# A change to a kernel

A Trainium2 kernel in Tile. Each change is traced through the code before it is run; then its result is given, and at the end why.

## The inputs

From the reference program:

~~~python
D_MODEL = 1024
BATCH = 1
SEQ = 256
DEPTH = 2
CONV_CH = 512
CONV_K = 31
DA_HEADS = 4
DA_SUB = 64
DA_QK = 2 * DA_SUB
DA_V = 128
ROT_DIM = DA_SUB // 4
ROPE_THETA = 500000.0
Q_BLOCK = 128
HG_HEADS = 4
HG_DK = 128
HG_DV = 128
HG_CHUNK = 32
MIX_WIDTH = 512
N_BRANCH = 3
N_GROUPS = 4
EXPERTS_PER_GROUP = 8
N_EXPERTS = N_GROUPS * EXPERTS_PER_GROUP
TOP_K = 2
D_EXPERT = 512
DN_ALPHA = (2 * DEPTH) ** 0.25
DN_BETA = (8 * DEPTH) ** -0.25
LN_EPS = 1e-5
SPLIT_SIZES = (
    2 * CONV_CH,
    DA_HEADS * DA_QK,
    DA_HEADS * DA_QK,
    DA_HEADS * DA_V,
    HG_HEADS * HG_DK,
    HG_HEADS * HG_DK,
    HG_HEADS * HG_DV,
    HG_HEADS * HG_DV,
    N_BRANCH * D_MODEL,
)
IN_COLS = sum(SPLIT_SIZES)
SPLIT_IDX = tuple(int(v) for v in np.cumsum(SPLIT_SIZES)[:-1])
kernel_name = "hybrid_conv_diffattn_hgrn2_hiermoe_deepnorm"
_drawn_inputs = setup_inputs
def setup_inputs(seed: int = 0) -> dict:
    key = jax.random.key(seed)
    ks = jax.random.split(key, 26)
    f32 = jnp.float32
    nrm = lambda k, shape, scale: jax.random.normal(k, shape, f32) * scale
    L, D = DEPTH, D_MODEL
    start = jax.random.randint(ks[1], (BATCH,), 0, 4096, dtype=jnp.int32)
    positions = (start[:, None] + jnp.arange(SEQ, dtype=jnp.int32)[None, :]).astype(jnp.int32)
    return {
        "x": jax.random.normal(ks[0], (BATCH, SEQ, D), f32),
        "positions": positions,
        "w_in": nrm(ks[2], (L, D, IN_COLS), D ** -0.5),
        "conv_w": nrm(ks[3], (L, CONV_K, CONV_CH), CONV_K ** -0.5),
        "conv_b": nrm(ks[4], (L, CONV_CH), 0.02),
        "conv_ln_g": 1.0 + nrm(ks[5], (L, CONV_CH), 0.02),
        "conv_ln_b": nrm(ks[6], (L, CONV_CH), 0.02),
        "da_lambda": nrm(ks[7], (L, 4, DA_SUB), 0.1),
        "da_norm_g": 1.0 + nrm(ks[8], (L, DA_V), 0.02),
        "hg_lb": nrm(ks[9], (L, HG_HEADS * HG_DK), 0.5),
        "hg_norm_g": 1.0 + nrm(ks[10], (L, HG_DV), 0.02),
        "w_branch": nrm(ks[11], (L, N_BRANCH, MIX_WIDTH, D), MIX_WIDTH ** -0.5),
        "b_gate": nrm(ks[12], (L, N_BRANCH, D), 0.02),
        "w_out": nrm(ks[13], (L, D, D), D ** -0.5 * DN_BETA),
        "ln1_g": 1.0 + nrm(ks[14], (L, D), 0.02),
        "ln1_b": nrm(ks[15], (L, D), 0.02),
        "router_group": nrm(ks[16], (L, D, N_GROUPS), D ** -0.5),
        "router_group_b": nrm(ks[17], (L, N_GROUPS), 0.01),
        "router_expert": nrm(ks[18], (L, N_GROUPS, D, EXPERTS_PER_GROUP), D ** -0.5),
        "router_expert_b": nrm(ks[19], (L, N_GROUPS, EXPERTS_PER_GROUP), 0.01),
        "exp_w1": nrm(ks[20], (L, N_EXPERTS, D, D_EXPERT), D ** -0.5),
        "exp_w3": nrm(ks[21], (L, N_EXPERTS, D, D_EXPERT), D ** -0.5),
        "exp_w2": nrm(ks[22], (L, N_EXPERTS, D_EXPERT, D), D_EXPERT ** -0.5 * DN_BETA),
        "ln2_g": 1.0 + nrm(ks[23], (L, D), 0.02),
        "ln2_b": nrm(ks[24], (L, D), 0.02),
    }
def setup_inputs(seed=0):
    import zlib
    import numpy as np
    out = dict(_drawn_inputs(seed))
    spreads = {}
    factors = {'conv_b': 5.856,
     'conv_ln_g': 21.78,
     'conv_ln_b': 21.997,
     'da_norm_g': 24.305,
     'hg_lb': 6.954,
     'hg_norm_g': 23.929,
     'b_gate': 8.0,
     'router_group_b': 29.434,
     'router_expert_b': 6.412}
    for name, (base, spread) in spreads.items():
        noise = np.random.default_rng([zlib.crc32(name.encode()), seed]).standard_normal(out[name].shape)
        drawn = base * np.exp(spread * noise) if base else spread * noise
        out[name] = __import__('jax').numpy.asarray(drawn.astype(out[name].dtype))
    for name, factor in factors.items():
        out[name] = (out[name] * factor).astype(out[name].dtype)
    return out
~~~

## The kernel

This version passes the check below. Parts that the changes do not touch are left out, as marked.

~~~python
import math
from contextlib import ExitStack, nullcontext
import numpy as np
import concourse.bass as bass
import concourse.tile as tile
from concourse import mybir
from concourse._compat import with_exitstack
F32 = mybir.dt.float32
F32R = mybir.dt.float32r
BF16 = mybir.dt.bfloat16
I32 = mybir.dt.int32
U32 = mybir.dt.uint32
AF = mybir.ActivationFunctionType
OP = mybir.AluOpType
AX = mybir.AxisListType
ENG = mybir.EngineType
PSUM = bass.MemoryType.PSUM
DEPTH = 2
NE = 32
STATIC = 4
GROUPS = [(8, 9), (10, 11), (12, 13), (0, 15), (14, 16, 17), (1, 18), (2, 19), (3, 20), (4, 27), (5, 26), (6, 25),
          (7, 21, 22), (23, 24)]
ORDER = [r for g in GROUPS for r in g]
def width(e):
    if e < STATIC:
        return 2
    r = ORDER[e - STATIC]
    return 3 if r < 7 else 2 if r < 15 else 1
FIRST = np.cumsum([0] + [width(e) for e in range(NE)]).tolist()
NB = 4 * (len(GROUPS) + STATIC // 2)
NS = NB - 2 * STATIC
OWNER = [e for e in range(NE) for _ in range(width(e))]
ALPHA = (2 * DEPTH) ** 0.25
EPS = 1e-5
KC = 31
RING_A = 5
RING_B = 8
RING_C = 5
RING_D = 3
RING_ORDER = "BBBBBBBBCCCCCAAAAADDD"
CONV_LOW = 1500
SPLIT_HIGH = 500
OUT_HIGH = 40
X1_HIGH = 200
W2_LOW = 0
SORT_LOW = 0
BEHIND = 7
RT_HIGH = 100
HG_LOW = -300
CV_LOW = 300
AT_LOW = 300
SHARE = (1, 2, 3)
SHARES = [1] * 15
CM = [0, 1, 5, 6, 9, 10, 11, 12, 13, 14]
TM = [2, 3, 4, 7, 8]
INV_FREQ = [1.0, 0.1939227432012558, 0.03760603070259094, 0.007292664609849453,
            0.0014142135623842478, 0.00027424818836152554, 5.3182957344688475e-05,
            1.0313385246263351e-05]
C_W, C_B, C_LG, C_LB, C_N = 0, 124, 128, 132, 136
G_B, G_LN, G_N = 0, 24, 56
F_UP = 363 + 32 + 2 * 52
R_LAM, R_DAG, R_HGG, R_RB = 0, 256, 384, 512
R_N = 548
def spill(e):
    return e < STATIC or 512 // (ORDER[e - STATIC] + 1) > 32 * width(e)
def _ranks():
    e = np.arange(NE)
    key = np.stack([np.where(e < STATIC, 0.0, 32.0), np.where(e < STATIC, 1.0e6, 0.0) - e])
    hold = [32 * width(i) if spill(i) else 1000 for i in e]
    own = [ORDER[i - STATIC] + STATIC for i in OWNER[2 * STATIC:]] + [-1] * (NB - len(OWNER))
    base = [32 * (b - FIRST[i]) for b, i in enumerate(OWNER)][2 * STATIC:] + [0] * (NB - len(OWNER))
    rows = np.concatenate([e[:STATIC], np.array(ORDER) + STATIC, key[0], key[1], hold, own, base])
    cols = np.zeros((128, 3))
    cols[:NE] = np.stack([e, key[0], key[1]], axis=1)
    return np.concatenate([np.broadcast_to(rows[None, :], (128, len(rows))), cols], axis=1)
def _lay(inputs):
    g = {k: np.asarray(v) for k, v in inputs.items()}
    L = DEPTH
# ... lines 79 to 90 left out
    def chan(v, n):
        return v.reshape(L, n, 128).transpose(0, 2, 1)
# ... lines 93 to 107 left out
    sums, masks = [], []
# ... lines 109 to 126 left out
NAMES = ("x", "xT", "pos", "w_cm", "w_tm", "w_br", "w_out", "w1", "w3", "w2", "conv", "chan", "hg_lb", "lnp",
         "rows", "wr", "c_sum", "c_lev", "c_f")
def bc(ap, shape):
    return ap.to_broadcast(shape)
def rowbc(ap_row, n):
    return bass.AP(tensor=ap_row.tensor, offset=ap_row.offset, ap=[[0, 128], [1, n]])
@with_exitstack
def kernel_body(ctx: ExitStack, tc: tile.TileContext, *aps, layers=DEPTH, experts=NE, dbg=None):
    nc = tc.nc
    A = dict(zip(NAMES, aps))
    out = aps[len(NAMES)]
    V, S, T, G = nc.vector, nc.scalar, nc.tensor, nc.gpsimd
    def probe(name, ap):
        if dbg is not None and name in dbg:
            nc.gpsimd.dma_start(dbg[name], ap)
    cp = ctx.enter_context(tc.tile_pool(name="const", bufs=1))
    ring_a = ctx.enter_context(tc.tile_pool(name="ring_a", bufs=RING_A))
    sm = ctx.enter_context(tc.tile_pool(name="small", bufs=2))
    lc = ctx.enter_context(tc.tile_pool(name="lc", bufs=1))
    behind = [None]
    def wload(src, first=None):
        src = src.rearrange("p a b -> p (a b)")
        ps = []
        for i in range(2):
            w = first
            if i > 0 or first is None:
                w = ring_a.tile([128, 2048], F32, name="wa")
                behind[0] = nc.sync.dma_start(w, src[:, 2048 * i:2048 * i + 2048])
            ps.append(w)
        return ps
    x = cp.tile([128, 2, 1024], F32, name="x")
    cf = cp.tile([128, F_UP], F32, name="cf")
    ident = cf[:, 0:128]
# ... lines 160 to 166 left out
    spread = cp.tile([128, 128], F32, name="spread")
    which = cp.tile([128, 4], F32, name="which")
    cub = cp.tile([128, 2, 128], BF16, name="cub")
    upperb, onesb = cub[:, 0, :], cub[:, 1, :]
    cos = cp.tile([128, 2, 8], F32, name="cos")
    sin = cp.tile([128, 2, 8], F32, name="sin")
    lbA = cp.tile([128, 4], F32, name="lbA")
    lbC = cp.tile([128, 4], F32, name="lbC")
    lbM = cp.tile([128, 4], F32, name="lbM")
    posi = cp.tile([128, 2], I32, name="posi")
    hlb = cp.tile([128, DEPTH, 4], F32, name="hlb")
    def rsqrt(dst, v, n, pool):
        ve = pool.tile([128, n], F32, name=f"rv{n}", bufs=2)
        V.tensor_scalar(ve, v, EPS, None, op0=OP.add)
        ti = pool.tile([128, n], I32, name=f"ri{n}", bufs=2)
        V.tensor_scalar(ti, ve.bitcast(I32), 1, None, op0=OP.logical_shift_right)
        y = pool.tile([128, n], F32, name=f"ry{n}", bufs=2)
        V.tensor_scalar(y.bitcast(I32), ti, -1, 0x5F3759DF, op0=OP.mult, op1=OP.add)
        for it in range(2):
            w = pool.tile([128, n], F32, name=f"rw{n}", bufs=2)
            u = pool.tile([128, n], F32, name=f"ru{n}", bufs=2)
# ... lines 188 to 197 left out
            y2 = pool.tile([128, n], F32, name=f"ry{n}", bufs=2)
# ... lines 199 to 205 left out
    def tables(rp):
        MAGIC = 12582912.0
        sh = [128, 2, 8]
        posf = rp.tile([128, 2], F32, name="posf")
        V.tensor_copy(posf, posi)
        ang = rp.tile(sh, F32, name="ang")
        V.tensor_tensor(ang, bc(posf.unsqueeze(2), sh), bc(cf[:, None, 192:200], sh), op=OP.mult)
        n = rp.tile(sh, F32, name="n")
# ... lines 214 to 216 left out
        nh = rp.tile(sh, F32, name="nh")
# ... lines 218 to 221 left out
        nl = rp.tile(sh, F32, name="nl")
# ... lines 223 to 230 left out
        for p in parts:
            for nn in (nh, nl):
                r2 = rp.tile(sh, F32, name="r2", bufs=2)
# ... lines 234 to 236 left out
        rc = rp.tile(sh, F32, name="rc")
        V.tensor_scalar(rc, r, -lim, lim, op0=OP.max, op1=OP.min)
        S.activation(sin, rc, AF.Sin)
        hs = rp.tile(sh, F32, name="hs")
        S.activation(hs, rc, AF.Sin, scale=0.5)
# ... lines 242 to 245 left out
        mx = rp.tile([128, 4], F32, name="mx")
        V.tensor_max(mx, hlb[:, 0, :], hlb[:, 1, :])
        e0 = rp.tile([128, 2, 4], F32, name="e0")
        V.tensor_sub(e0, hlb, bc(mx[:, None, :], [128, 2, 4]))
        S.activation(e0, e0, AF.Exp)
        sm_ = rp.tile([128, 4], F32, name="sm_")
# ... lines 252 to 254 left out
        lbv = rp.tile([128, 4], F32, name="lbv")
# ... lines 256 to 258 left out
        for src, dst in ((lbv, lbA), (lbM, lbC)):
            z = rp.tile([128, 4], F32, name="z", bufs=2)
            V.tensor_scalar(z, src, 0.0, -1.0e30, op0=OP.is_le, op1=OP.mult)
            c = rp.tile([128, 4], F32, name="c", bufs=2)
# ... lines 263 to 265 left out
    def ln_stats(st, tb, half):
        V.bn_stats(st[:, tb, half, :], x[:, tb, 512 * half:512 * half + 512])
    def ln_scales(st, tb):
        mv = sm.tile([128, 2], F32, name=f"lnmv{tb}")
        V.bn_aggr(mv, st[:, tb])
        rs = sm.tile([128, 1], F32, name=f"lnrs{tb}")
        rsqrt(rs, mv[:, 1:2], 1, sm)
        return mv[:, 0:1], rs
    def normalize(tb, mean, rs, eng):
        if eng is S:
            nm = sm.tile([128, 1], F32, name="nm")
            V.scalar_tensor_tensor(nm, mean, -1.0, rs, op0=OP.mult, op1=OP.mult)
        for h in range(2):
            xv = x[:, tb, 512 * h:512 * h + 512]
            if eng is S:
                S.activation(xv, xv, AF.Identity, bias=nm, scale=rs)
            else:
                V.tensor_scalar(xv, xv, mean, rs, op0=OP.subtract, op1=OP.mult)
    def affine(dst, g, b, eng, scale=1.0):
        for tb in range(2):
            for c in (slice(0, 512), slice(512, 1024)):
                eng.tensor_mul(dst[:, tb, c], x[:, tb, c], g[:, 0, c])
                eng.tensor_add(dst[:, tb, c], dst[:, tb, c], b[:, 0, c])
                if scale != 1.0:
                    eng.tensor_scalar(dst[:, tb, c], dst[:, tb, c], scale, None, op0=OP.mult)
    def split(hi, lo, src):
        S.copy(hi, src)
        V.tensor_sub(lo, src, hi)
    for l in range(layers):
        lin = 0.8 - 0.6 * math.exp(-0.3 * l)
        if l > 0:
            lnc = lc.tile([128, 32], F32, name="lnc")
            nc.sync.dma_start(lnc, A["chan"][l - 1][:, G_LN:G_LN + 32])
        ch = lc.tile([128, G_N], F32, name="ch")
        lam = lc.tile([128, 1], F32, name="lam")
        wsum = lc.tile([128, 72], F32, name="wsum")
        left = ExitStack()
        right = ExitStack()
        sp = left.enter_context(tc.tile_pool(name="sp", bufs=4, reuse_waits="tile"))
        xp = left.enter_context(tc.tile_pool(name="xp", bufs=1, reuse_waits="tile"))
        pmm = left.enter_context(tc.tile_pool(name="pmm", bufs=2, space=PSUM, reuse_waits="tile"))
        p1 = left.enter_context(tc.tile_pool(name="p1", bufs=3, space=PSUM, reuse_waits="tile"))
        wk = right.enter_context(tc.tile_pool(name="wk", bufs=1, side="right", reuse_waits="tile"))
        def T4(shape, dt=F32):
            return wk.tile(shape, dt, name="t4", bufs=3)
        def P1(shape):
            return p1.tile(shape, F32, name="p1")
        def PC(shape):
            return p1.tile(shape, F32, name="pc", bufs=1)
        xh = xp.tile([128, 8, 256], F32R, name="xh")
        xl = xp.tile([128, 8, 256], F32R, name="xl")
        wr = xp.tile([128, 8, 36], F32, name="wr")
        row = wk.tile([128, R_N], F32, name="row")
        first = None
        if l == 0:
            src = A["w_cm"][0, CM.index(1)].rearrange("p a b -> p (a b)")
            first = ring_a.tile([128, 2048], F32, name="wa")
# ... lines 323 to 348 left out
        def wsplit(wv, dst=None, high=SPLIT_HIGH):
            if dst is None:
                hi = sp.tile([128, 512], F32R, name="whi")
                lo = sp.tile([128, 512], F32R, name="wlo")
            else:
                hi, lo = dst
            npiece[0] += 1
            with tc.high_priority(offset=high if npiece[0] > 4 else 0):
                S.copy(hi, wv)
                (V if npiece[0] > 4 * l and npiece[0] % 4 < share[0] else G).tensor_sub(lo, wv, hi)
            return hi, lo
        def mm3(ps, a, b, first, last):
            (ah, al), (bh, bl) = a, b
            T.matmul(ps, ah, bh, start=first, stop=False)
            T.matmul(ps, ah, bl, start=False, stop=False)
            T.matmul(ps, al, bh, start=False, stop=last)
        def chunk_cm(c):
# ... lines 366 to 368 left out
            ps = pmm.tile([128, 4, 256], F32, name="mm")
# ... lines 370 to 380 left out
        def mm_tm(ps, wp, k, tb, ah, al):
            tt = slice(128 * tb, 128 * tb + 128)
            mm3(ps, (ah[:, k, tt], al[:, k, tt]), wp, k == 0, k == 7)
        def chunk_tm(src, ah, al, high=SPLIT_HIGH, c=None):
            if c is not None:
                share[0] = SHARES[c]
            w = wload(src)
            ps = pmm.tile([128, 2, 512], F32, name="mm")
            for k in range(8):
                o = 512 * (k % 4)
                wp = wsplit(w[k // 4][:, o:o + 512], high=high)
                for tb in range(2):
                    mm_tm(ps[:, tb, :], wp, k, tb, ah, al)
            return ps
# ... lines 395 to 397 left out
            def matmul(*a, **k):
                with tc.high_priority(offset=-low[0]):
                    T.matmul(*a, **k)
            @staticmethod
            def transpose(*a, **k):
                with tc.high_priority(offset=-low[0]):
                    T.transpose(*a, **k)
        yT = [xp.tile([128, 4, 256], F32, name=f"yT{n}") for n in range(3)]
        yl = xp.tile([128, 4, 256], F32R, name="yl")
        merged = xp.tile([128, 8, 256], F32, name="merged")
        def rms_rsqrt(po):
            ssq = wk.tile([128, 4], F32, name="ssq", bufs=2)
            scr = T4([128, 4, 128])
            for h in range(4):
                S.activation(scr[:, h, :], po[:, h, :], AF.Square, accum_out=ssq[:, h:h + 1])
            V.tensor_scalar(ssq, ssq, 1.0 / 128, None, op0=OP.mult)
            rs = wk.tile([128, 4], F32, name="rs4", bufs=2)
            rsqrt(rs, ssq, 4, wk)
            return rs
        def to_yT(n, y, tb):
            pt = P1([128, 4, 128])
            for h in range(4):
                T.transpose(pt[:, h, :], y[:, h, :], ident)
            S.copy(yT[n][:, :, 128 * tb:128 * tb + 128], pt)
        cw = wk.tile([128, C_N], F32, name="cw")
        nc.sync.dma_start(cw, A["conv"][l])
        V.tensor_scalar(cw[:, C_W:C_W + 4 * KC], cw[:, C_W:C_W + 4 * KC], 0.5, None, op0=OP.mult)
        u = wk.tile([128, 4, 286], F32, name="u")
        G.memset(u[:, :, 0:30], 0.0)
        yc = wk.tile([128, 4, 256], F32, name="yc")
# ... lines 428 to 447 left out
        A4 = wk.tile([128, 4, 1024], F32, name="A4")
# ... lines 449 to 452 left out
        S.activation(ab, ab, AF.Exp, scale=-1.0)
        S.activation(ab, ab, AF.Ln, bias=1.0)
# ... lines 455 to 474 left out
        lth = wk.tile([128, 2, 512], F32R, name="v")
# ... lines 476 to 484 left out
        masks = wk.tile([128, 256], F32, name="masks")
# ... lines 486 to 496 left out
        T.matmul(pw, ones, ws, start=True, stop=True)
        V.tensor_copy(wsum[:, 0:36], pw[:, 0:36])
        V.tensor_add(wsum[:, 36:72], pw[:, 36:72], row[:, R_RB:R_RB + 36])
        csum = wk.tile([128, 1152], F32R, name="csum")
        clev = wk.tile([128, 7, 128], F32, name="clev")
        cst = wk.tile([128, 1152], F32, name="E", bufs=2)
# ... lines 503 to 508 left out
        if l == 0:
            nc.sync.dma_start(posi, A["pos"])
            nc.sync.dma_start(hlb, A["hg_lb"])
            upper = wk.tile([128, 128], F32, name="ytok")
# ... lines 513 to 520 left out
        S.activation(th, pq, AF.Tanh, scale=0.5)
# ... lines 522 to 524 left out
        if l == 0:
            nc.sync.dma_start(x, A["x"].rearrange("b p d -> p b d"))
            with tc.tile_pool(name="rot", bufs=1, side="right") as rp:
                tables(rp)
        S.copy(vh, pi)
        pg = chunk_tm(A["w_tm"][l, TM.index(8)], xh, xl, c=8)
        S.activation(sg, pg, AF.Tanh, scale=0.5)
        V.scalar_tensor_tensor(sg, sg, 1.0, pg, op0=OP.add, op1=OP.mult)
        sgv = A4[:, 2, :].rearrange("p (a v) -> p a v", v=128)
        V.scalar_tensor_tensor(sgv, sgv, 0.5, bc(row[:, None, R_HGG:R_HGG + 128], [128, 8, 128]), op0=OP.mult, op1=OP.mult)
        att = [wk.tile([128, 4, 128], F32, name=f"att{tb}") for tb in range(2)]
# ... lines 536 to 541 left out
        def half_of(t, lv, s):
            t = t.rearrange("p h (n s i) -> p h n s i", s=2, i=64 >> lv)[:, :, :, s, :]
            return t[:, :, 0, :] if lv == 0 else t[:, :, :, 0] if lv == 6 else t
        ax = None
        for part in (1, 0):
            E = []
            for tb in range(2):
                ts = slice(128 * tb, 128 * tb + 128)
                et = wk.tile([128, 4, 512], F32, name="E", bufs=2)
# ... lines 551 to 588 left out
        for tb in range(2):
# ... lines 590 to 596 left out
            y = wk.tile([128, 4, 128], F32, name="ytok")
# ... lines 598 to 612 left out
        vv = wk.tile([128, 2], F32, name="cvv", bufs=2)
        V.tensor_scalar(vv, pv, 1.0 / 512, None, op0=OP.mult)
        rs = wk.tile([128, 2], F32, name="crs", bufs=2)
# ... lines 616 to 623 left out
        S.activation(sq, yc, AF.Tanh, scale=0.5)
# ... lines 625 to 627 left out
        lms = wk.tile([128, 2], F32, name="lms", bufs=2)
        lmt = wk.tile([128, 64], F32, name="ytok")
# ... lines 630 to 635 left out
        V.tensor_scalar(lam, lam, float(np.float32(lin)), None, op0=OP.add)
        A4 = wk.tile([128, 4, 1024], F32, name="A4")
        qkt = wk.tile([128, 2, 2, 512], F32, name="qk")
        qk = [qkt[:, i] for i in range(2)]
        qkT = [A4[:, i, :].rearrange("p (h t) -> p h t", h=4) for i in range(2)]
        for i, c in enumerate((2, 3)):
# ... lines 642 to 646 left out
            m1, m2 = (wk.tile([128, 2, 8, 8], F32, name=n_) for n_ in ("m1", "m2"))
# ... lines 648 to 663 left out
        va = wk.tile([128, 2, 512], F32, name="va")
        S.copy(va, pva)
        for tb in range(2):
            nk = 128 * (tb + 1)
            po = P1([128, 4, 128])
            for half in range(2):
                pr = wk.tile([128, 2, 2, nk], F32, name="E", bufs=2)
                su = wk.tile([128, 2, 2], F32, name="asu", bufs=2)
# ... lines 672 to 677 left out
                for sub in range(2):
                    ps = pss[sub]
                    V.tensor_add(ps[:, :, nk - 128:nk], ps[:, :, nk - 128:nk], bc(negm[:, None, :], [128, 2, 128]))
                    mx = wk.tile([128, 2], F32, name="amx", bufs=2)
# ... lines 682 to 686 left out
                r2 = wk.tile([128, 2], F32, name="ar2", bufs=2)
# ... lines 688 to 705 left out
            y = wk.tile([128, 4, 128], F32, name="ytok")
# ... lines 707 to 713 left out
        for step, n in enumerate((2, 0, 1)):
            share[0] = SHARE[step]
            if step == 1 and l > 0:
                gb = [xp.tile([128, 1, 1024], F32, name=n_) for n_ in ("yh", "yl")]
# ... lines 718 to 720 left out
            gt = xp.tile([128, 8, 256], F32, name="gt", bufs=2)
# ... lines 722 to 726 left out
            yh = xp.tile([128, 4, 256], F32R, name="yh")
            if step > 0:
                yl = xp.tile([128, 4, 256], F32R, name="yl")
            split(yh, yl, yT[n])
            w = wload(A["w_br"][l, n])
            for half in range(2):
                ps = pmm.tile([128, 4, 256], F32, name="mm")
# ... lines 734 to 752 left out
        st = sm.tile([128, 2, 2, 6], F32, name="lnst")
        wh = [xp.tile([128, 2, 512], F32R, name=n) for n in ("yT2", "yT0")]
        wl = [xp.tile([128, 2, 512], F32R, name="yT1"),
              xp.tile([128, 4, 512], F32R, name="gt", bufs=2)[:, 0:2, :]]
        xT = xp.tile([128, 8, 256], F32, name="merged")
        lg, gp = lc.tile([128, 2, 36], F32, name="lg"), lc.tile([128, 2, 8], F32, name="gp")
        gm, em = lc.tile([128, 2, 8], F32, name="gm"), lc.tile([128, 2, 8], F32, name="em")
        gi, ei = lc.tile([128, 2, 8], U32, name="gi"), lc.tile([128, 2, 8], U32, name="ei")
        ml = lc.tile([128, 2, 36], F32, name="ml")
        M, Mb = lc.tile([128, 2, 2, 32], F32, name="M"), lc.tile([128, 2, 32], BF16, name="Mb")
        code, cntf = lc.tile([128, 2, 32], F32, name="code"), lc.tile([128, 32], F32, name="cntf")
        cnt0 = lc.tile([1, STATIC], I32, name="cnt0")
        num, kcol, rank = (lc.tile([32, 1], F32, name=n) for n in ("num", "kcol", "rank"))
        krow, perm = (lc.tile([32, 32], F32, name=n) for n in ("krow", "perm"))
        cnt, who = lc.tile([1, 33], I32, name="cnt"), lc.tile([1, 32], I32, name="who")
        permb, over = lc.tile([32, NS], F32, name="permb"), lc.tile([1, 33], F32, name="over")
        G.memset(gp, -3.0e38)
        def residual(ps, tb, half):
            xv = x[:, tb, 512 * half:512 * half + 512]
            V.scalar_tensor_tensor(xv, xv, ALPHA, ps, op0=OP.mult, op1=OP.add)
            ln_stats(st, tb, half)
        def raw_T(tb, half):
            pt = P1([128, 4, 128])
            for d in range(4):
                c = 512 * half + 128 * d
                T.transpose(pt[:, d, :], x[:, tb, c:c + 128], ident)
            S.copy(xT[:, 4 * half:4 * half + 4, 128 * tb:128 * tb + 128], pt)
        def route(tb):
            PR = (PC, P1)[tb]
# ... lines 782 to 786 left out
            nrs = sm.tile([128, 1], F32, name="nrs")
            V.tensor_scalar(nrs, rs, -1.0, None, op0=OP.mult)
            lgT = sp.tile([36, 128], F32, name="whi")
# ... lines 790 to 834 left out
        ps = chunk_tm(A["w_out"][l, 0], xh, xl, OUT_HIGH)
# ... lines 836 to 840 left out
        for tb in range(2):
            ps = pmm.tile([128, 512], F32, name="mm")
# ... lines 843 to 857 left out
        ring_b = left.enter_context(tc.tile_pool(name="ring_b", bufs=RING_B, side="right", reuse_waits="tile"))
        ring_c = left.enter_context(tc.tile_pool(name="ring_c", bufs=RING_C, side="right", reuse_waits="tile"))
        ring_d = left.enter_context(tc.tile_pool(name="ring_d", bufs=RING_D, side="right", reuse_waits="tile"))
        rings = {"A": (ring_a, "wa"), "B": (ring_b, "wb"), "C": (ring_c, "wc"), "D": (ring_d, "wd")}
        ep = left.enter_context(tc.tile_pool(name="ep", bufs=1, reuse_waits="tile"))
        ew = left.enter_context(tc.tile_pool(name="ew", bufs=2, reuse_waits="tile"))
        pq = left.enter_context(tc.tile_pool(name="pq", bufs=1, space=PSUM, reuse_waits="tile"))
# ... lines 865 to 869 left out
        def room():
            pool, name = rings[RING_ORDER[turns[0] % len(RING_ORDER)]]
            turns[0] += 1
            return pool.tile([128, 2048], F32, name=name)
        def rows_of(which):
            gb = room().rearrange("p (i d) -> p i d", i=2)
            for i in range(2):
                nc.sync.dma_start(gb[:, i, :], rowbc(A["lnp"][l, 2 * which + i], 1024))
            return gb
        def take(e, m, i):
            w = room()
            loaded.setdefault(e, ([None] * 2, [None] * 2, [None] * 2))[m][i] = w
            return e, m, i, w
        def fetch(e, m, i, w, n=None):
            src = A[("w1", "w3", "w2")[m]][l]
            if m == 2 and e == experts - 1:
                src = src.rearrange("e p f c -> p e f c")[:, bass.ds(n, 1), :, 512 * i:512 * i + 512]
                for p in range(2):
                    f = slice(2 * p, 2 * p + 2)
                    nc.sync.dma_start(w.rearrange("p (e f c) -> p e f c", e=1, f=4)[:, :, f], src[:, :, f])
                return
            src = src.rearrange("e p a b -> p e (a b)")
            src = src[:, e:e + 1] if n is None else src[:, bass.ds(n, 1)]
            parts = 2 if e == experts - 1 else 1
            for p in range(parts):
                c = 2048 // parts
                nc.sync.dma_start(w[:, c * p:c * p + c].unsqueeze(1), src[:, :, 2048 * i + c * p:2048 * i + c * p + c])
# ... lines 897 to 900 left out
        def PB(tag, shape, bufs):
            return pq.tile(shape, F32, name=tag, bufs=bufs)
        x1 = [[ep.tile([128, 1024], F32R, name=n) for n in ("yh", "yl")]]
        x1b = ew.tile([128, 2, 1024], F32R, name="xg")
        x1.append([x1b[:, i] for i in range(2)])
        g2 = ep.tile([128, 2, 256], F32, name="g")
        gT = ep.tile([128, 3, 2, 64], F32, name="gT")
        listed = ep.tile([128, 2, 2, NS], F32, name="listed")
        comb = ep.tile([128, 2, 32], F32, name="comb")
        code_s, comb_s = listed[:, 0], listed[:, 1]
        for tb in range(2):
            with tc.high_priority(offset=X1_HIGH if tb == 0 else 0):
                for h in range(2):
                    c = slice(512 * h, 512 * h + 512)
                    S.copy(x1[tb][0][:, c], x[:, tb, c])
                    (G, (G, V)[tb])[h].tensor_sub(x1[tb][1][:, c], x[:, tb, c], x1[tb][0][:, c])
        def affine_g(dst, src, k):
            g, b = ch[:, G_LN + k:G_LN + k + 1], ch[:, G_LN + 8 + k:G_LN + 9 + k]
            if k % 2:
                return S.activation(dst, src, AF.Identity, bias=b, scale=g)
            return V.tensor_scalar(dst, src, g, b, op0=OP.mult, op1=OP.add)
        def gather(xg, gt, n):
            step = 512 // n
            for d0 in range(0, 8, step):
                pg = PB(("gt", "y")[d0 // step % 2], [128, step, n], 1)
                for d in range(step):
                    c = slice(128 * (d0 + d), 128 * (d0 + d) + 128)
                    for tb in range(2):
                        mm = T.matmul(pg[:, d, :], x[:, tb, c], gt[:, tb, :], start=tb == 0, stop=tb == 1)
                done = [affine_g(xg[:, d0 + d, :], pg[:, d, :], d0 + d) for d in range(step)]
            return [i.ins for i in (mm, *done[-2:])]
        def slots(gt, tb, n=256):
            V.tensor_tensor(gt[:, tb, 0:n].rearrange("p (b s) -> p b s", s=32), bc(slot[:, None, 0:32], [128, n // 32, 32]),
                            bc(code_s[:, tb, b0 - 8:b0 - 8 + n // 32].unsqueeze(2), [128, n // 32, 32]), op=OP.is_equal)
        def weigh(ws, gt, of, n=2):
            gf = gt.bitcast(F32) if gt.dtype == F32R else gt
            pw = PB("gt", [128, n, 4], 1)
            for i in range(n):
                for tb in range(2):
                    T.matmul(pw[:, i, :], gf[:, tb, 128 * i:128 * i + 128], of(tb, i), start=tb == 0, stop=tb == 1)
            wm = ew.tile([128, 2, 4], F32, name="wm", bufs=1)
            V.tensor_mul(wm[:, 0:n], pw, bc(which[:, None, :], [128, n, 4]))
            pw = PB("gt", [128, n, 4], 1)
            T.matmul(pw, spread, wm[:, 0:n], start=True, stop=True)
            S.copy(ws[:, 0:n], pw)
        def turn(gt, n=2):
            gf = gt.bitcast(F32) if gt.dtype == F32R else gt
            pt = PB("gt", [128, n, 2, 128], 1)
            for i in range(n):
                for tb in range(2):
                    T.transpose(pt[:, i, tb, :], gf[:, tb, 128 * i:128 * i + 128], ident)
            st = ew.tile([128, 2, 2, 128], F32R, name="st")
            S.copy(st[:, 0:n], pt)
            return st
        gt = ew.tile([128, 2, 256], F32R, name="gt4", bufs=1)
        xg_next = ew.tile([128, 8, 256], F32, name="xg")
        pg = [PB(tag, [128, 2, 256], n) for tag, n in (("h", 2), ("h", 2), ("y", 1), ("gt", 1))]
        po = [[PB(f"po{half}{tb}", [128, 512], 1) for tb in range(2)] for half in range(2)]
        none = ep.tile([128, 128], BF16, name="none")
# ... lines 960 to 972 left out
        yh, yl = (ep.tile([128, 1024], F32R, name=n) for n in ("yh", "yl"))
        gd = ep.tile([128, 2, 4], F32, name="gd")
        V.tensor_sub(gd, lg[:, :, 0:4], bc(gm[:, :, 0:1], [128, 2, 4]))
        S.activation(gd, gd, AF.Exp)
        gsum = ep.tile([128, 2], F32, name="gsum")
        V.tensor_reduce(gsum, gd, axis=AX.X, op=OP.add)
        wt = ep.tile([128, 2, 3], F32, name="wt")
# ... lines 980 to 989 left out
        ws_next = ew.tile([128, 2, 4], F32, name="ws")
        def swiglu(g, p1_, p3_, ws, parts=1):
            n = g.shape[1] // parts
            for i in range(parts):
                c = slice(n * i, n * (i + 1))
                S.activation(g[:, c], p1_[:, c], AF.Tanh, scale=0.5)
                V.scalar_tensor_tensor(g[:, c], g[:, c], 1.0, p1_[:, c], op0=OP.add, op1=OP.mult)
                V.scalar_tensor_tensor(g[:, c], g[:, c], ws, p3_[:, c], op0=OP.mult, op1=OP.mult)
        def transpose_g(dst, g, p=0, parts=1):
            pt = PB("gt", [128, 4, 64], 1)
            for f in range(4):
                T.transpose(pt[:, f, :], g[:, 128 * f:128 * f + 128], ident[p:p + 64, p:p + 64])
                m = 4 // parts
                if f % m == m - 1:
                    S.copy(dst[:, f + 1 - m:f + 1, :], pt[:, f + 1 - m:f + 1, :])
        def mm_hidden(pa, pb, xs, W, ks):
            for k in ks:
                o = slice(512 * (k % 4), 512 * (k % 4) + 512)
                T.matmul(pa, xs(k), W[0][k // 4][:, o], start=k == 0, stop=k == 7)
                T.matmul(pb, xs(k), W[1][k // 4][:, o], start=k == 0, stop=k == 7)
        def mm_out(pa, pb, gT, W):
            for f in range(4):
                w = W[2][f // 2]
                o = 1024 * (f % 2)
                T.matmul(pa, gT[:, f, :], w[:, o:o + 512], start=f == 0, stop=f == 3)
                T.matmul(pb, gT[:, f, :], w[:, o + 512:o + 1024], start=f == 0, stop=f == 3)
        for g in (yh.bitcast(F32), yl.bitcast(F32)):
            G.memset(g, 0.0)
        turned = []
        def lists():
            pt = PB("gt", [32, 2, 2, 128], 1)
            for i, src in enumerate((code, comb)):
                for tb in range(2):
                    T.transpose(pt[:, i, tb, :], src[:, tb, :], ident)
            turned.append(ew.tile([32, 2, 2, 128], F32, name="gt4", bufs=1))
            S.copy(turned[0], pt)
        def arrange():
            pt = PB("gt", [128, 2, 2, NS], 1)
            for i in range(2):
                for tb in range(2):
                    T.matmul(pt[:, i, tb, :], turned[0][:, i, tb, :], permb, start=True, stop=True)
            V.tensor_sub(code_s, pt[:, 0], bc(base_of[:, None, :], [128, 2, NS]))
            S.copy(comb_s, pt[:, 1])
        def scatter(st):
            for half in range(2):
                hv = slice(512 * half, 512 * half + 512)
                for tb in range(2):
                    T.matmul(po[half][tb], st[:, tb, :], yh[:, hv], start=False, stop=False)
                    T.matmul(po[half][tb], st[:, tb, :], yl[:, hv], start=False, stop=False)
        regs = {}
        def tokens(e, n):
            _, v = nc.values_load_multi_w_load_instructions(
                cnt0[0:1, 0:n] if e < STATIC else cnt[0:1, e:e + n], min_val=0, max_val=256,
                engines=[ENG.PE, ENG.DVE, ENG.Activation])
            regs.update(zip(range(e, e + n), v))
        def extra(W, code_of, comb_of, base):
            g1 = ew.tile([128, 2, 64], F32, name="og", bufs=1)
            for tb in range(2):
                V.tensor_scalar(g1[:, tb, :], slot, float(base), code_of(tb), op0=OP.add, op1=OP.is_equal)
            def T2(shape):
                return ew.tile(shape, F32, name="ov", bufs=1)
            xo = T2([128, 8, 64])
            gather(xo, g1, 64)
            w = ew.tile([64, 1], F32, name="wso", bufs=1)
            pw = PB("gt", [64, 1], 1)
            for tb in range(2):
                T.matmul(pw, g1[:, tb, :], comb_of(tb), start=tb == 0, stop=tb == 1)
            S.copy(w, pw)
            ps = PB("h", [128, 512], 2)
            mm_hidden(ps[0:64], ps[64:128], lambda k: xo[:, k, :], W, range(8))
            g = T2([64, 512])
            swiglu(g, ps[0:64], ps[64:128], w)
            gt = ew.tile([128, 4, 64], F32, name="sto", bufs=1)
            transpose_g(gt, g)
            ps = PB("y", [128, 512], 1)
            pa, pb = ps[0:64, :], ps[64:128, :]
            mm_out(pa, pb, gt, W)
            pt = PB("gt", [64, 2, 128], 1)
            for tb in range(2):
                T.transpose(pt[:, tb, :], g1[:, tb, :], ident)
            st = ew.tile([64, 2, 128], F32, name="sto", bufs=1)
            S.copy(st, pt)
            for half, src in enumerate((pa, pb)):
                y = T2([64, 512])
                S.copy(y, src)
                for tb in range(2):
                    T.matmul(po[half][tb], st[:, tb, :], y, start=False, stop=False)
        def spilled():
            ws_ = [room() for _ in range(6)]
            W = [ws_[0:2], ws_[2:4], ws_[4:6]]
            engines = [ENG.PE, ENG.DVE, ENG.Activation, ENG.SP]
            n = nc.values_load(cnt[0:1, 32:33], min_val=-1000, max_val=256, engines=engines)
            with tc.If(n > 0, preferred_fallthrough_block=False):
                for e in range(experts):
# ... lines 1084 to 1088 left out
                    with tc.If(n > held, preferred_fallthrough_block=False):
# ... lines 1090 to 1099 left out
                        for base in range(held + 64, most, 64):
                            with tc.If(n > base, preferred_fallthrough_block=False):
                                extra(W, *of, base)
        def blocks(e, what, b=0):
            with tc.If(regs[e] > 32 * b, preferred_fallthrough_block=True) if b > 0 or e >= STATIC else nullcontext():
                what(b)
                if b + 1 < width(e):
                    blocks(e, what, b + 1)
        def place_of(b):
            return slice(64 * (b % 2), 64 * (b % 2) + 64), b // 2
        def hidden(e):
            W = loaded[e]
            def block(b):
                xg, ws = lists_of[(FIRST[e] + b) // 8]
                j = (FIRST[e] + b) % 8
                ps = PB("h", [128, 256], 2)
                for k in range(8):
                    for q in range(4):
                        f = 512 * (k % 4) + 256 * (q % 2)
                        T.matmul(ps[32 * q:32 * q + 32, :], xg[:, k, 32 * j:32 * j + 32], W[q // 2][k // 4][:, f:f + 256],
                                 start=k == 0, stop=k == 7)
                o, i = place_of(b)
                swiglu(g2[o, i], ps[0:64], ps[64:128], ws[o, j // 4, j % 4:j % 4 + 1])
            blocks(e, block)
        def split_y(parts, o, n):
            for p, c in parts:
                S.copy(yh[o:o + n, c], p)
            for p, c in parts:
                V.tensor_sub(yl[o:o + n, c], p, yh[o:o + n, c])
        def project(e):
            W = loaded[e][2]
            def block(b):
                o = 32 * ((FIRST[e] + b) % 4)
                ps = PB("y", [128, 256], 1)
                for f in range(4):
                    s = 32 * (f // 2)
                    for q in range(4):
                        c = 1024 * (f % 2) + 256 * q
                        T.matmul(ps[32 * q:32 * q + 32, :], gT[:, b, f % 2, s:s + 32], W[f // 2][:, c:c + 256],
                                 start=f == 0, stop=f == 3)
                split_y([(ps[32 * q:32 * q + 32, :], slice(256 * q, 256 * q + 256)) for q in range(4)], o, 32)
            blocks(e, block)
        sts, sizes_sp = {}, {}
        def turn_g(e):
            def block(b):
                o, i = place_of(b)
                pt = PB("gt", [128, 2, 64], 1)
                for f in range(2):
                    T.transpose(pt[:, f, :], g2[o, i, 128 * f:128 * f + 128], ident[o, o])
                S.copy(gT[:, b], pt)
            blocks(e, block)
        def between(e):
            if e == 0:
                weigh(ws_next, gt, lambda tb, i: bc(comb[:, tb, 2 * i:2 * i + 2].unsqueeze(2), [128, 2, 2]))
            if e > 1 and FIRST[e - 1] % 4 == 0:
                scatter(sts[FIRST[e - 1] // 4 - 1])
            if e > 0:
                turn_g(e - 1)
            if e == experts - 2:
                for half in range(2):
                    for tb in range(2):
                        T.matmul(po[half][tb], ident, x[:, tb, 512 * half:512 * half + 512], start=False, stop=False)
        lists_of = {0: (xg_next, ws_next)}
        tokens(0, STATIC)
        last = experts - 1
        for e in range(experts):
            if e == last:
# ... lines 1167 to 1179 left out
            if e == last - 1:
                scatter(sts[NB // 4 - 2])
            b0 = 8 * len(lists_of)
            if b0 < NB and OWNER[b0] == e + 2:
                n = min(8, NB - b0) // 4
                gt = ew.tile([128, 2, 256], F32, name="gt4", bufs=1)
                for tb in range(2):
                    slots(gt, tb, 128 * n)
                xg_next = ew.tile([128, 8, 256], F32, name="xg")
                with ExitStack() as after:
                    for ins in gather(xg_next[:, :, 0:128 * n], gt[:, :, 0:128 * n], 128 * n):
                        after.enter_context(tc.issue_after(ins))
                    end = next((i for i in range(e + 2, experts) if FIRST[i] >= b0 + 8), experts)
                    tokens(e + 2, end - e - 2)
                ws_next = ew.tile([128, 2, 4], F32, name="ws")
                weigh(ws_next, gt, lambda tb, i: comb_s[:, tb, b0 - 8 + 4 * i:b0 - 4 + 4 * i], n)
                lists_of[b0 // 8] = xg_next, ws_next
                st = turn(gt, n)
                for i in range(n):
                    sts[b0 // 4 + i] = st[:, i]
            if e == experts - 7:
                spilled()
            pieces = []
            while ahead and ahead[0] in [p for g in groups[:e + 4] for p in g]:
                pieces.append(ahead.pop(0))
            for d in dict.fromkeys(p[0] for p in pieces):
# ... lines 1206 to 1216 left out
            if e == experts - 4:
# ... lines 1218 to 1221 left out
        st = sm.tile([128, 2, 2, 6], F32, name="lnst")
        ov = out.rearrange("b (t p) d -> p (b t) d", p=128)
        o = 32 * (FIRST[last] % 4)
        lst = sts[NB // 4 - 1]
        for half in range(2):
            ps = PB("h", [128, 512], 2) if half == 0 else PB("y", [128, 512], 1)
            if half == 0:
                turn_g(last)
            with tc.If(regs[last] > 0, preferred_fallthrough_block=True):
                for f in range(4):
                    s = 32 * (f // 2)
                    for q in range(4):
                        c = 512 * f + 128 * q
                        T.matmul(ps[32 * q:32 * q + 32, 0:128], gT[:, 0, f % 2, s:s + 32],
                                 loaded[last][2][half][:, c:c + 128], start=f == 0, stop=f == 3)
                split_y([(ps[32 * q:32 * q + 32, 0:128], slice(512 * half + 128 * q, 512 * half + 128 * q + 128))
                         for q in range(4)], o, 32)
            hv = slice(512 * half, 512 * half + 512)
            for tb in range(2):
                T.matmul(po[half][tb], lst[:, tb, :], yh[:, hv], start=False, stop=False)
                T.matmul(po[half][tb], lst[:, tb, :], yl[:, hv], start=False, stop=True)
                V.bn_stats(st[:, tb, half, :], po[half][tb])
        mv, rs = sm.tile([128, 2, 2], F32, name="lnmv"), sm.tile([128, 2], F32, name="lnrs")
# ... lines 1245 to 1247 left out
        if l < layers - 1:
            nm = sm.tile([128, 1], F32, name="nm")
# ... lines 1250 to 1262 left out
_INS = ("x", "positions", "w_in", "conv_w", "conv_b", "conv_ln_g", "conv_ln_b", "da_lambda", "da_norm_g",
        "hg_lb", "hg_norm_g", "w_branch", "b_gate", "w_out", "ln1_g", "ln1_b", "router_group",
        "router_group_b", "router_expert", "router_expert_b", "exp_w1", "exp_w3", "exp_w2", "ln2_g", "ln2_b")
def kernel(**inputs):
# ... lines 1267 to 1271 left out
    for name in NAMES:
        a = laid[name]
        arrays[f"in_{name}_dram"] = a
        args.append(nc.dram_tensor(f"in_{name}_dram", a.shape, mybir.dt.from_np(a.dtype), kind="ExternalInput").ap())
    args.append(nc.dram_tensor("out_0_dram", (1, 256, 1024), F32, kind="ExternalOutput").ap())
# ... lines 1277 to 1281 left out
~~~

## The check

Each version is built for the chip and then run in the instruction-level simulator with its race detector on. The run must end, and the outputs must be finite and agree with the reference within bounds. A version can fail by a data race, a semaphore race, a deadlock, NaN or inf, wrong values, a read of memory that it has not written, or a refusal by the build. The simulator fills memory that was never written with NaN and refuses most reads of bytes that still belong to an earlier tile. Tile gives a tile its slot at its first write; tiles of one tag take their slots in the order in which the code first writes them, while other ready work may be reordered; a deadlock over slots is found when the kernel is built.

## Change 1, to the kernel above

~~~diff
--- before.py
+++ after.py
@@ -922,7 +922,8 @@
         def gather(xg, gt, n):
             step = 512 // n
             for d0 in range(0, 8, step):
-                pg = PB(("gt", "y")[d0 // step % 2], [128, step, n], 1)
+                tag = ("gt", "h", "y", "h")[d0 // step % 4]
+                pg = PB(tag, [128, step, n], 1 + (tag == "h"))
                 for d in range(step):
                     c = slice(128 * (d0 + d), 128 * (d0 + d) + 128)
                     for tb in range(2):
@@ -1013,7 +1014,7 @@
                 o = 1024 * (f % 2)
                 T.matmul(pa, gT[:, f, :], w[:, o:o + 512], start=f == 0, stop=f == 3)
                 T.matmul(pb, gT[:, f, :], w[:, o + 512:o + 1024], start=f == 0, stop=f == 3)
-        for g in (yh.bitcast(F32), yl.bitcast(F32)):
+        for g in (g2, yh.bitcast(F32), yl.bitcast(F32)):
             G.memset(g, 0.0)
         turned = []
         def lists():
@@ -1128,9 +1129,10 @@
                 V.tensor_sub(yl[o:o + n, c], p, yh[o:o + n, c])
         def project(e):
             W = loaded[e][2]
+            py = PB("y", [128, 2, 256], 1)
             def block(b):
                 o = 32 * ((FIRST[e] + b) % 4)
-                ps = PB("y", [128, 256], 1)
+                ps = py[:, b % 2]
                 for f in range(4):
                     s = 32 * (f // 2)
                     for q in range(4):
@@ -1141,13 +1143,13 @@
             blocks(e, block)
         sts, sizes_sp = {}, {}
         def turn_g(e):
-            def block(b):
+            n = width(e)
+            pt = PB("gt", [128, n, 2, 64], 1)
+            for b in range(n):
                 o, i = place_of(b)
-                pt = PB("gt", [128, 2, 64], 1)
                 for f in range(2):
-                    T.transpose(pt[:, f, :], g2[o, i, 128 * f:128 * f + 128], ident[o, o])
-                S.copy(gT[:, b], pt)
-            blocks(e, block)
+                    T.transpose(pt[:, b, f, :], g2[o, i, 128 * f:128 * f + 128], ident[o, o])
+            S.copy(gT[:, 0:n], pt)
         def between(e):
             if e == 0:
                 weigh(ws_next, gt, lambda tb, i: bc(comb[:, tb, 2 * i:2 * i + 2].unsqueeze(2), [128, 2, 2]))
@@ -1180,7 +1182,7 @@
             if e == last - 1:
                 scatter(sts[NB // 4 - 2])
             b0 = 8 * len(lists_of)
-            if b0 < NB and OWNER[b0] == e + 2:
+            if b0 < NB and (OWNER[b0] == e + 2 or b0 == NB - 4 and e == experts - 6):
                 n = min(8, NB - b0) // 4
                 gt = ew.tile([128, 2, 256], F32, name="gt4", bufs=1)
                 for tb in range(2):
@@ -1189,8 +1191,8 @@
                 with ExitStack() as after:
                     for ins in gather(xg_next[:, :, 0:128 * n], gt[:, :, 0:128 * n], 128 * n):
                         after.enter_context(tc.issue_after(ins))
-                    end = next((i for i in range(e + 2, experts) if FIRST[i] >= b0 + 8), experts)
-                    tokens(e + 2, end - e - 2)
+                    end = next((i for i in range(OWNER[b0], experts) if FIRST[i] >= b0 + 8), experts)
+                    tokens(OWNER[b0], end - OWNER[b0])
                 ws_next = ew.tile([128, 2, 4], F32, name="ws")
                 weigh(ws_next, gt, lambda tb, i: comb_s[:, tb, b0 - 8 + 4 * i:b0 - 4 + 4 * i], n)
                 lists_of[b0 // 8] = xg_next, ws_next
@@ -1214,7 +1216,7 @@
                     n = nc.values_load(who[0:1, d:d + 1], min_val=0, max_val=NE - 1, engines=[ENG.SP])
                     for w in ws_:
                         fetch(*w, n)
-            if e == experts - 4:
+            if e == experts - 6:
                 gb = rows_of(0)
                 affine(x, gb[:, 0:1], gb[:, 1:2], G, ALPHA)
         if l == layers - 1:
~~~

### Trace

1. Hunks in order.
- a. `gather`: the PSUM tag cycles gt, h, y, h instead of gt, y. Tag h has bufs 2.
- b. `g2` joins the GpSimd memset list.
- c. `project`: one `py` [128,2,256], tag y, is allocated outside the `If` blocks. Block b uses `py[:, b % 2]`.
- d. `turn_g`: no `blocks`. One `pt` [128,n,2,64], tag gt, all n blocks transposed, one copy into `gT[:, 0:n]`.
- e. The last list (b0 = NB-4) may be built at e = 26. This touches ew tags gt4, xg, ws, wm, st.
- f. `tokens` starts at `OWNER[b0]`.
- g. `rows_of(0)` and `affine(x, ...)` move from e = 28 to e = 26.

2. Constants. NB = 4·(13+2) = 60, so NB-4 = 56. ORDER = 8,9,10,11,12,13,0,15,14,16,17,1,18,2,19,3,20,4,27,5,26,6,25,7,21,22,23,24.
- Widths for e = 0..9 are all 2, so FIRST[4] = 8 and FIRST[10] = 20.
- From e = 10: 3,1,2,1,1,3,1,3,1,3,1,3,1,3,1,3,1,2,1,1,1,1.
- FIRST[10..31] = 20,23,24,26,27,28,31,32,35,36,39,40,43,44,47,48,51,52,54,55,56,57, total 58.
- OWNER[8,16,24,32,40,48,56] = 4, 8, 12, 17, 21, 25, 30.
- The old lists are built at e = 2, 6, 10, 15, 19, 23, 28.

The old last gather at e = 28 preceded the `affine` of that same trip.

3. Hunk e, triggering. After e = 23 there are 7 lists, so b0 = 56. Python reads the test as `OWNER == e+2 or (b0 == 56 and e == 26)`. It fires at e = 26 with n = min(8,4)//4 = 1. At e = 27, b0 = 64 ≥ NB, so it is not repeated. `comb_s[:, tb, 48:52]` and `code_s[..., 48:52]` lie inside NS = 52.

4. Hunk f. For the lists at e = 2..23, OWNER[b0] equals e+2, so the call is as before. At e = 26 no FIRST reaches 64, so end = 32 and the call is `tokens(30, 2)`, the same `cnt[0:1, 30:32]`. At that moment regs 25..29 (from `tokens(25,5)` at e = 23) are partly live, so two more values per engine are held: at most 7. The passing code held regs 21..24 partly live plus five new ones at e = 23, which is a similar count.

5. Hunk e, slots. Can an earlier allocation wait on a release that lies later in program order?
- `xg` has bufs 2 (pool `ew`). The order is x1b, list 0, list 8, ..., list 48, list 56. List 56 takes the slot of list 40, whose experts are 21..24. Their `hidden` calls precede trip 26. List 48 stays in the other slot.
- `ws` follows the same rotation, and the last reader of list 40 is `swiglu` in hidden(24).
- `gt4` has bufs 1. The earlier gt was consumed by gather, weigh and turn at e = 23.
- `st` has bufs 2. The new st takes the slot holding sts[10] and sts[11]. `between` runs `scatter(sts[FIRST[e-1]//4 - 1])` when FIRST[e-1]%4 == 0. At e = 24, FIRST[23] = 44 gives sts[10]. At e = 26, FIRST[25] = 48 gives sts[11].

So the release falls in trip 26 itself. The calls of hidden, between and project sit in lines 1167 to 1179, which are left out. They stand above the list block, and `between` is called nowhere else in the printed loop. With `between(26)` there, scatter(sts[11]) is written before `turn(gt, 1)`, and 26 is the earliest trip that works. sts[12] (e = 28) and sts[13] (e = 30) sit in the other slot.

6. Hunk g. Does any reader of the raw `x` now follow the in-place `affine`?
- `gather` reads `x[:, tb, c]`. The last list gather is at e = 26, written above the `if e == experts - 6` line.
- `spilled()` runs at e = 25 and its `extra` gathers come earlier.
- The identity matmul into `po` at `e == experts - 2` needs the affined x and still comes later.

Tile orders the GpSimd write after the PE reads of x.

`rows_of` takes a `room()` slot two trips earlier, which shifts the rotation over RING_ORDER (21 slots). Pieces are taken up to `groups[:e + 4]` before it. `groups` and `ahead` are left out, so the live set cannot be counted.

7. Hunk a. For n = 256, step = 2 and d0//step = 0..3 gives gt, h, y, h, each [128,2,256] fp32 = 2 KiB, one bank. For n = 128, step = 4 gives gt, h. For n = 64 in `extra`, step = 8 gives gt only. Tag h keeps bufs 2, matching `PB("h", ..., 2)`, and `pg` already uses [128,2,256] under h. The bank total stays po 4 + h 2 + y 1 + gt 1 = 8. Each h tile is written and drained within the gather. `ps` in `hidden` lives inside its block, so no h tile is held across.

The groups d = 0, 1 share a bank. The group for d closes (`stop=tb == 1`) before the next `start`.

8. Hunk c. `py` is 2 KiB per partition, still one bank. Block 0 writes columns 0:256, block 1 writes 256:512, block 2 writes 0:256 again. The Trainium skill, "PSUM — Partial Sum Buffer", states that a first matmul clears the written bits over the whole bank for its quadrants and leaves the data. Block 0's group has finished at f = 3 before block 1 starts, so only bits are lost, and `split_y` reads data. Every group begins with `start=f == 0`.

Could PE write columns 256:512 while ScalarE or VectorE reads 0:256 of the same bank? Both accesses are to one tile, where Tile serializes same-bank pairs of two engines. Block 2's rewrite of `py[:, 0]` is a plain WAR on that tile.

For e ≥ 4 the first write lies inside `tc.If`. If the branch is skipped, all readers are skipped too, since they are nested in the same blocks. The printed `gT` and `g2` already cross `If` boundaries this way, although a first write inside one is new.

9. Hunks b and d. `pt` for n = 3 is 3·2·64·4 = 1536 bytes, inside one bank. `place_of` gives b0: partitions 0:64, i 0; b1: 64:128, i 0; b2: 0:64, i 1.

Skipped blocks now read g2 unconditionally. `g2[0:64, 1]` is first needed at e = 10 and may be unwritten, and the memset of hunk b defines it. Stale values reach `gT[:, b]`, but `project` and the final stage read them only under `regs[e] > 32*b`. The copy reads all of `pt`, every column of which is written.

The removed `If` blocks carried no data waits. Tile still orders swiglu, transpose and copy.

10. Hunk d, neighbours on PE. Previously each block had its own `pt`, and with bufs 1 block 1's transposes waited for block 0's `S.copy`. Now, for any expert of width ≥ 2, PE issues back to back:
- b0: `g2[0:64, 0, ...]` with `ident[0:64, 0:64]` into `pt[:, 0, f]`
- b1: `g2[64:128, 0, ...]` with `ident[64:128, 64:128]` into `pt[:, 1, f]`

The skill's TensorE page says the row tile comes from the operands' start partition, and that different row groups run concurrently. These are row tiles 0 and 64, both writing partitions 0..127 of the same bank. The PSUM page states that different row tiles may not access one bank at once, that software must synchronize them, and that this raises a collision. Tile gives two TensorE instructions queue order only. The columns are disjoint (0:128 against 128:256), so no data dependency links them and nothing closes this.

The first occurrence is `turn_g(0)` in `between(1)` of layer 0, where width is 2 and there is no condition.

11. Weighing. Steps 3 to 9 close, apart from the unseen ring rotation and the first write of `py` inside an `If`, which are possible build issues only. Step 10 is a bank conflict between two row tiles with the former wait removed, met on every schedule at e = 1. The forecast is a PSUM bank race, provided the detector models concurrency between row tiles.

Verdict before the run: it fails with a data race (chance of passing: 27 in 100).

### Result

The version failed with a data race.

~~~text
PsumBankConflict: PSUM bank conflict (core 0): PE WRITE(gt_3891) and the earlier PE WRITE(gt_3891) both use PSUM bank 3, partitions 0-31, and nothing orders them: the earlier instruction is PE instruction #1960 and engine PE is only synchronized with PE instructions through #1946. PSUM collision: two Tensor Engine matmuls from different row tiles (stationary operands at SBUF partitions 0 and 64, tiling mode 64x128) write the same PSUM bank quadrant (partitions 0-127 and 0-127) without ordering. The PE array runs different row tiles of one tiling mode concurrently; on trn2 this is NRT error 1004 (PSUM_COLLISION) at 4 or more fp32 columns per matmul and silently wrong sums at 1-2 columns.
Prior Instruction I-3893 :  PE Matmult out=[dt.float32@gt_3891_set+64:[[256, 128], [1, 64]]] in=[dt.float32@cf_68_set:[[499, 64], [1, 64]], dt.float32@g_3662_set+128:[[512, 64], [1, 128]]] start_tensor_calc=True stop_tensor_calc=True is_transpose=True tile_size=(64, 128) tile_position=(0, 0) 
Current Instruction I-3894 :  PE Matmult out=[dt.float32@gt_3891_set+128:[[256, 128], [1, 64]]] in=[dt.float32@cf_68_set+32000:[[499, 64], [1, 64]], dt.float32@g_3662_set+32768:[[512, 64], [1, 128]]] start_tensor_calc=True stop_tensor_calc=True is_transpose=True tile_size=(64, 128) tile_position=(64, 0) 
~~~

## Trying a fix

Step 10 found this fault: gt_3891 is the shared pt, I-3893 (tile position 0, offset 64, block 0) and I-3894 (position 64, offset 128, block 1) are its transposes. A repair must put a cross-engine wait between row tiles, since no PSUM bank is spare.

~~~diff
--- before.py
+++ after.py
@@ -1145,10 +1145,12 @@
         def turn_g(e):
             n = width(e)
-            pt = PB("gt", [128, n, 2, 64], 1)
-            for b in range(n):
-                o, i = place_of(b)
-                for f in range(2):
-                    T.transpose(pt[:, b, f, :], g2[o, i, 128 * f:128 * f + 128], ident[o, o])
-            S.copy(gT[:, 0:n], pt)
+            for p in range(min(n, 2)):
+                pt = PB("gt", [128, 2, 2, 64], 1)
+                for b in range(p, n, 2):
+                    o, i = place_of(b)
+                    for f in range(2):
+                        T.transpose(pt[:, i, f, :], g2[o, i, 128 * f:128 * f + 128], ident[o, o])
+                for b in range(p, n, 2):
+                    S.copy(gT[:, b], pt[:, b // 2])
         def between(e):
             if e == 0:
~~~

Each pt now takes one row tile: blocks 0 and 2, then block 1. Tag gt has one slot, so block 1's first transpose waits for the ScalarE copies of the first pt, which themselves wait for its transposes. A pt takes 1 KiB, and the total stays eight banks. All copied columns are written. The remaining risk is a second fault behind the first, above all py shared across nested If blocks, or the moved affine; the build already accepted those. Chance of passing: 82 in 100.

The patched version passed the check.

The passing run confirms the named fault and shows that no second one was hidden in this check; the patched version was not run on a chip. The patch cures the fault with the order that the earlier per-block tiles gave. It gives up the single copy and the single `pt`. The words "must put a cross-engine wait between row tiles" in the try are too strong: a tile of another tag, and so another bank, for block 1, or operands that all start at partition 0, would also do. Hunks that no run tested alone are not proven.

## Why change 1 failed

The rule is in the Trainium skill, "PSUM — Partial Sum Buffer": different row tiles of one tiling mode must not write one bank × quadrant without synchronization, even at disjoint columns. Before the change each block took a fresh `pt` of tag gt with bufs 1, and that slot's wait for the `S.copy` kept the row tiles apart. A chip would be harmed: each transpose writes 64 fp32 columns, and that page reports error 1004 from 4 columns up.

The trace in hindsight. Step 10 decided it and holds. One remark in step 8 is false: a first write inside an `If` to a tile taken outside it is not new, since the printed final stage already takes `ps` before `with tc.If(regs[last] > 0, preferred_fallthrough_block=True):` and first writes it inside. The message settles the doubt in step 11 about whether the detector models row tiles. Step 5 rested on left-out lines for the place of `between(26)`, and step 6 on the unseen `groups` and `ahead`. The patched version keeps the early list, the moved `rows_of` and `py` with its first write inside an `If`, so those doubts close for the build and the simulator.

To carry over. When matmuls or transposes that each had their own PSUM tile are merged into one tile, compare the start partitions of their operands: different row tiles of one tiling mode writing one bank × quadrant need a wait or an explicit drain between them, or separate banks, even at disjoint columns.
